# A change to a kernel

A Trainium2 kernel in raw Bass. Each change is traced through the code before it is run; then its result is given, and at the end why.

## The inputs

From the reference program:

~~~python
D_MODEL = 1024
BATCH = 1
SEQ = 1024
DEPTH = 2
GLA_HEADS = 4
GLA_DK = 32
GLA_DV = 64
GLA_RANK = 16
GLA_GATE_TEMP = 16.0
DIFF_HEADS = 4
DIFF_HD = 64
DIFF_DV = 2 * DIFF_HD
HGRN_HEADS = 4
HGRN_DK = 64
HGRN_DV = 64
CHUNK = 16
Q_BLOCK = 128
ROPE_THETA = 10000.0
EPS = 1e-6
F_FLOOR = 1e-30
GLA_W = GLA_HEADS * GLA_DV
DIFF_W = DIFF_HEADS * DIFF_DV
HGRN_W = HGRN_HEADS * HGRN_DV
MIX_W = GLA_W + DIFF_W + HGRN_W
IN_SIZES = (
    GLA_HEADS * GLA_DK, GLA_HEADS * GLA_DK, GLA_W, GLA_W, GLA_RANK, GLA_RANK,
    DIFF_HEADS * 2 * DIFF_HD, DIFF_HEADS * 2 * DIFF_HD, DIFF_W, DIFF_W,
    HGRN_HEADS * HGRN_DK, HGRN_HEADS * HGRN_DK, HGRN_HEADS * HGRN_DK, HGRN_W, HGRN_W,
)
IN_W = sum(IN_SIZES)
DEPTH_2 = 1
CHUNK_2 = 64
PLE_DIM = 256
D_MIX = D_MODEL
D_CONV = D_MIX // 2
D_LRU = D_MIX - D_CONV
CONV_HEADS = 8
LRU_HEADS = 8
LRU_HEAD_DIM = D_LRU // LRU_HEADS
CONV_WIDTH = 31
LRU_CONV_WIDTH = 4
LRU_C = 8.0
N_GROUPS = 4
EXPERTS_PER_GROUP = 8
TOP_K = 2
def setup_inputs(seed=0):
    out = dict(first_inputs(seed))
    for name, value in second_inputs(seed + 1).items():
        if name != "x":
            out[name + "_2"] = value
    return out
def setup_inputs(seed=0):
    import zlib
    import numpy as np
    out = dict(_drawn_inputs(seed))
    spreads = {}
    factors = {'conv_dw_b_2': 3.787,
     'conv_ln_g_2': 3.069,
     'conv_ln_b_2': 5.168,
     'lru_b_r_2': 46.23,
     'lru_b_i_2': 29.845,
     'b_group_2': 5.073,
     'b_expert_2': 5.536,
     'g_ple_2': 8.0,
     'g_ple_proj_2': 3.886}
    for name, (base, spread) in spreads.items():
        noise = np.random.default_rng([zlib.crc32(name.encode()), seed]).standard_normal(out[name].shape)
        drawn = base * np.exp(spread * noise) if base else spread * noise
        out[name] = __import__('jax').numpy.asarray(drawn.astype(out[name].dtype))
    for name, factor in factors.items():
        out[name] = (out[name] * factor).astype(out[name].dtype)
    return out
~~~

## The kernel

This version passes the check below. Parts that the changes do not touch are left out, as marked.

~~~python
from contextlib import ExitStack
import math
import numpy as np
import concourse.bass as bass
from concourse import mybir
F32 = mybir.dt.float32
I32 = mybir.dt.int32
U32 = mybir.dt.uint32
ALU = mybir.AluOpType
ACT = mybir.ActivationFunctionType
AX = mybir.AxisListType
P = 128
D = 1024
SEQ = 1024
DEPTH = 2
KT = D // P
TT = SEQ // P
HALF = 512
EPS = 1e-6
F_FLOOR = 1e-30
GLA_HEADS, GLA_DK, GLA_DV, GLA_RANK, GATE_TEMP = 4, 32, 64, 16, 16.0
DIFF_HEADS, DIFF_HD = 4, 64
# ... lines 23 to 28 left out
C_PRE, C_BA, C_GLAN, C_HGRNN, C_LB, C_FLAG, C_DN, C_N = 0, 8, 10, 11, 12, 16, 17, 18
R_POST, R_LQ, R_LINIT, R_N = 0, 1024, 1280, 1282
S_LQ, S_LINIT, S_N = 0, 256, 258
K_ID, K_H, K_COS, K_SIN, K_LM, K_NH, K_EPS, K_N = 0, 128, 256, 1280, 2304, 3200, 3201, 3202
# ... lines 33 to 36 left out
    def wait(self, eng, key):
        eng.wait_ge(self.sem, self.order[key])
    def all(self, eng):
        eng.wait_ge(self.sem, len(self.order))
class Chain:
    def __init__(self, eng, sem):
        self.eng, self.sem, self.n = eng, sem, 0
    def did(self, ins):
        self.n += 1
        ins.then_inc(self.sem, 1)
        return self.n
    def wait(self, n=None):
        self.eng.wait_ge(self.sem, self.n if n is None else n)
    def link(self, ins):
        self.did(ins)
        self.wait()
def rsqrt_of_mean(nc, chain, out, total, n, minus_half):
    chain.link(nc.gpsimd.tensor_scalar(out, total, 1.0 / n, EPS, ALU.mult, ALU.add))
    return nc.gpsimd.tensor_tensor(out, out, minus_half, ALU.pow)
# ... lines 56 to 58 left out
        last = nc.scalar.activation(to[32 * j:32 * j + 32], src[other:other + 32], ACT.Copy, scale=1.0 if j % 2 else -1.0)
    return last
def layer_front(nc, S, tag, x_tile, col, hT, K, wv_dram, rows, cols, vt, small, first_loads, params, roots):
    with ExitStack() as ctx:
        sb = lambda name, shape, dt=F32: ctx.enter_context(nc.sbuf_tensor(tag + name, shape, dt))
# ... lines 64 to 78 left out
        with nc.Block() as block:
# ... lines 80 to 129 left out
            def _(dve):
                if params:
                    dve.wait_ge(params[2], 48)
                for t in range(TT):
# ... lines 134 to 138 left out
                    root = (rstd if roots is None else roots)[:, t:t + 1]
# ... lines 140 to 191 left out
def gated_scans(nc, S, ctx, tag, l, w_in, wa2, wt, s_w, hT, vt, gt, qk, y_dram, K, cols):
# ... lines 193 to 206 left out
    banks = list(head)
# ... lines 208 to 211 left out
    sb = lambda name, shape, dt=F32: ctx.enter_context(nc.sbuf_tensor(tag + name, shape, dt))
# ... lines 213 to 217 left out
    G = sb("gs_G", [P, NU, 2, TT])
# ... lines 219 to 303 left out
    def tensor(pe):
# ... lines 305 to 335 left out
        def scores(u, v, g):
# ... lines 337 to 340 left out
            for i in range(4):
                at = (4 * f + i) * P
# ... lines 343 to 425 left out
    def norm_root(act, u, vt):
# ... lines 427 to 430 left out
        nc.scalar.activation(rt[:], slot("n", u, vt)[:].rearrange("p a n -> p (a n)"), ACT.Sqrt, scale=1.0 / GLA_DV,
                             bias=K[:, K_EPS:K_EPS + 1]).then_inc(n_root.sem, 1)
# ... lines 433 to 537 left out
        last = nc.vector.tensor_tensor(half(yo, f), half(yo, f), half(rt[:], f), ALU.mult)
        if f == 1:
            last.then_inc(y_done.sem, 1)
    def vector(dve):
        c = Chain(dve, s_chain)
        V = nc.vector
# ... lines 544 to 599 left out
        def states(u):
# ... lines 601 to 609 left out
            for i in range(TT - 1):
                for d in range(2):
                    n = i if d == 0 else TT - 1 - i
                    j, at = where(d, n)
# ... lines 614 to 635 left out
        def finish(u):
            for vt in range(units[u]["nv"]):
                m = fin.index((u, vt))
                o_sq.wait(dve, (u, vt))
                gain = cols[:, C_GLAN:C_GLAN + 1] if u == 0 else cols[:, C_HGRNN:C_HGRNN + 1]
                gno = (0, 2, 3)[u] + vt
                bank_read.wait(dve, (f"g{gno}", 1))
                if m:
                    dve.wait_ge(s_yo, 16 * m)
                V.scalar_tensor_tensor(yo, slot("o", u, vt)[:].rearrange("p a n -> p (a n)"), gain, gate[:, gno % 2],
                                       ALU.mult, ALU.mult).then_inc(o_used.sem, 1)
                if u + 1 < NU and vt == units[u]["nv"] - 1:
                    prepare(u + 1)
                if m < len(fin) - 1:
                    n_root.wait(dve, (u, vt))
                    c.link(V.reciprocal(rt[:], rt[:]))
                    o_used.wait(dve, (u, vt))
                    V.tensor_tensor(yo, yo, rt[:], ALU.mult).then_inc(y_done.sem, 1)
# ... lines 654 to 699 left out
    last = fin[-1]
# ... lines 701 to 710 left out
def layer_attend(nc, S, ctx, tag, scans, wqk_dram, w_out, x_tile, x_out, hT, vt, gt, qk01, small, y_dram, post_dram, K, roots):
    N = len(ATT_STEPS)
    turns = [(h, w, f) for h in range(2, 4) for w in range(2) for f in range(2)]
    sb = lambda name, shape, dt=F32: ctx.enter_context(nc.sbuf_tensor(tag + name, shape, dt))
# ... lines 715 to 737 left out
    s_s, s_m, s_e, s_w2, s_t2, s_wT, s_pv, s_y, s_yt, s_ye, s_c = (
# ... lines 739 to 758 left out
    with nc.Block() as block:
# ... lines 760 to 785 left out
        def _(pool):
# ... lines 787 to 791 left out
            for g in range(END + 1):
# ... lines 793 to 796 left out
                at = product_at(g)
# ... lines 798 to 899 left out
        def _(act):
# ... lines 901 to 912 left out
            def exponentials(g, c):
# ... lines 914 to 916 left out
                nc.scalar.activation(e[:, g % 2, c, :], ps_s[c], ACT.Exp,
                                     bias=st[:, g, c:c + 1], scale=DIFF_HD ** -0.5,
                                     accum_out=st[:, g, 2 + c:3 + c]).then_inc(s_e, 1)
            for g in range(END):
# ... lines 921 to 925 left out
                if 6 <= g < N + 6:
# ... lines 927 to 929 left out
                    if ha < 2:
                        to = y01[:, ha, ia * P:(ia + 1) * P]
                    else:
                        to = y23[:, ia % 2, ha - 2, :]
# ... lines 934 to 1026 left out
def bass_stack(nc, d, roots):
    x_all = nc.dram_tensor("x_layers", [DEPTH + 1, SEQ, D], F32, kind="Internal").ap()
    y_dram = nc.dram_tensor("mixed", [KT, P, SEQ], F32, kind="Internal").ap()
    with ExitStack() as ctx:
        sb = lambda name, shape, dt=F32: ctx.enter_context(nc.sbuf_tensor(name, shape, dt))
        K = sb("consts", [P, K_N])
# ... lines 1033 to 1046 left out
        for l in range(DEPTH):
            sems, tag = [], "uv"[l] + "_"
            def S(name):
                sems.append(nc.alloc_semaphore(name=tag + name))
                return sems[-1]
            with ExitStack() as lctx:
                sb = lambda name, shape, dt=F32: lctx.enter_context(nc.sbuf_tensor(tag + name, shape, dt))
                hT = sb("hT", [P, KT, SEQ])
# ... lines 1055 to 1079 left out
CT = D_CONV // P
CONV_W, LRU_W, LRU_C = 31, 4, 8.0
N_GROUPS, PER_GROUP = 4, 8
N_EXP = N_GROUPS * PER_GROUP
D_EXP = 512
FT = D_EXP // P
PLE = 256
# ... lines 1087 to 1092 left out
N_SLOTS = (N_PASS + N_OVER) * P
# ... lines 1094 to 1096 left out
ARENA = 20 * 2048
A_Y = CT * (CONV_W - 1 + SEQ) + CT * (LRU_W - 1 + SEQ)
A_X = A_Y + 2 * CT * SEQ
R2_FFN, R2_B, R2_PLE, R2_PROJ, R2_FIN, R2_N = 0, 1024, 1060, 2084, 3108, 4132
(K2_ONE, K2_MEAN, K2_TRI, K2_REV, K2_REVG, K2_E, K2_O, K2_TOK, K2_EPS, K2_REVC, K2_EC, K2_BASE, K2_CAP, K2_ERM, K2_I, K2_THR, K2_N) = (
    0, 128, 256, 384, 416, 420, 452, 468, 476, 477, 478, 479, 607, 735, 863, 991, 991 + N_SLOTS // P + 1)
def mixer(nc, S, arena, x_tile, w_dram, wr_dram, w_out_dram, hT, K, K2, cols, params, roots, zero, clear_extra):
# ... lines 1104 to 1115 left out
    with ExitStack() as ctx:
        sb = lambda name, shape, dt=F32: ctx.enter_context(nc.sbuf_tensor(name, shape, dt))
        taken = [0]
        def take(*shape):
            n = math.prod(shape)
            flat = arena[:, taken[0]:taken[0] + n]
            taken[0] += n
            if len(shape) == 1:
                return flat
            if len(shape) == 2:
                return flat.rearrange("p (a b) -> p a b", b=shape[1])
            return flat.rearrange("p (a b c) -> p a b c", b=shape[1], c=shape[2])
# ... lines 1128 to 1140 left out
        w_out = arena[:, 0:KT * D]
# ... lines 1142 to 1162 left out
        bank = lambda b: pp[use_no[b] % 4]
# ... lines 1164 to 1184 left out
        with nc.Block() as block:
# ... lines 1186 to 1211 left out
            def _(pool):
# ... lines 1213 to 1215 left out
                for tap in range(1, CONV_W):
# ... lines 1217 to 1219 left out
                    ins = nc.gpsimd.tensor_tensor(cb[:, j], cb[:, j], prod[:, tap % 3], ALU.add)
# ... lines 1221 to 1225 left out
            def _(pe):
                def turn(t):
                    normed(pe, t)
                    if t >= 2:
                        pe.wait_ge(h_ready, t - 1)
                    for k in range(KT):
                        last = nc.tensor.transpose(p_t[:, t % 2, k, :], xn[:, t % 4, k * P:(k + 1) * P], ident)
                    last.then_inc(x_turned, 1)
# ... lines 1234 to 1281 left out
            def _(act):
                def products(taps):
                    j = POOL_TILE
                    for tap in taps:
# ... lines 1286 to 1290 left out
                        to = prod[:, tap % 3] if tap else cb[:, j]
# ... lines 1292 to 1309 left out
                def conv_bias(j):
# ... lines 1311 to 1315 left out
                    nc.scalar.activation(cb[:, j], src, ACT.Identity,
                                         bias=cols[:, C2_CB + j:C2_CB + j + 1]).then_inc(c_ready.sem, 1)
                def short_bias(j):
                    lconv.wait(act, j)
                    nc.scalar.activation(xr[:, j], short_out(j), ACT.Identity,
                                         bias=cols[:, C2_LCB + j:C2_LCB + j + 1]).then_inc(xr_ready.sem, 1)
# ... lines 1322 to 1363 left out
                for j in tiles:
                    for w in range(2):
                        for f in range(2):
# ... lines 1367 to 1369 left out
                            nc.scalar.activation(half((ra, ia)[w][:, j], f), bank(b)[:], ACT.Sigmoid,
                                                 bias=cols[:, col:col + 1]).then_inc(gate_read.sem, 1)
                act.wait_ge(s_nl, 1)
                for j in tiles:
                    gate_read.wait(act, ("w", j, 0, 1))
                    nc.scalar.activation(th[:, j], ra[:, j], ACT.Tanh, scale=sp_[:, 3, j:j + 1]).then_inc(s_th, 1)
                for j in tiles:
                    act.wait_ge(s_th, j + 1)
                    nc.scalar.activation(ra[:, j], ra[:, j], ACT.Exp, scale=sp_[:, 5, j:j + 1]).then_inc(s_a, 1)
                for j in tiles:
                    nc.scalar.activation(th[:, j], th[:, j], ACT.Sqrt, scale=-1.0).then_inc(s_rt, 1)
                evacuate("l1")
                for j in tiles:
                    act.wait_ge(s_nrm, j + 1)
                    nc.scalar.activation(cb[:, j], cb[:, j], ACT.Silu, scale=cols[:, C2_LG + j:C2_LG + j + 1],
                                         bias=cols[:, C2_LB + j:C2_LB + j + 1]).then_inc(y_conv, 1)
# ... lines 1386 to 1388 left out
            def _(dve):
# ... lines 1390 to 1397 left out
                def conv(j, taps):
                    acc = conv_out[j]
                    for tap in taps:
                        src = ub[:, j, tap:tap + SEQ]
                        if tap:
                            c.wait(marks[j])
                            ins = nc.vector.scalar_tensor_tensor(acc, src, conv_col(tap, j), acc, ALU.mult, ALU.add)
# ... lines 1405 to 1411 left out
                def short_conv(j):
# ... lines 1413 to 1418 left out
                    for tap in range(LRU_W):
                        wcol = cols[:, C2_LW + tap * CT + j:C2_LW + tap * CT + j + 1]
                        src = xb[:, j, tap:tap + SEQ]
                        if tap:
                            c.wait()
                            ins = nc.vector.scalar_tensor_tensor(acc, src, wcol, acc, ALU.mult, ALU.add)
# ... lines 1425 to 1494 left out
                for j in tiles:
# ... lines 1496 to 1498 left out
                    c.link(nc.vector.scalar_tensor_tensor(i_, ra[:, j], 1.0, i_, ALU.add, ALU.mult))
                    dve.wait_ge(s_rt, j + 1)
                    c.link(nc.vector.tensor_tensor(i_, i_, th[:, j], ALU.mult))
                    c.link(nc.vector.tensor_tensor_scan(th[:, j], ra[:, j], i_, 0.0, ALU.mult, ALU.add))
# ... lines 1503 to 1505 left out
    return ap.rearrange("p (c k) -> p k c", k=parts)
class Programs:
# ... lines 1508 to 1514 stand in the diff
        taken = [0]
        def take(*shape):
            n = math.prod(shape)
            flat = space[:, taken[0]:taken[0] + n]
            assert taken[0] + n <= space.shape[1]
            taken[0] += n
            if len(shape) == 1:
                return flat
            if len(shape) == 2:
                return flat.rearrange("p (a b) -> p a b", b=shape[1])
            return flat.rearrange("p (a b c) -> p a b c", b=shape[1], c=shape[2])
        return take
# ... lines 1527 to 1533 stand in the diff
    hT = take(2, KT, P)
    ss = sb("nr_ss", [P, TT])
    rstd = sb("nr_r", [P, TT])
# ... lines 1537 to 1551 stand in the diff
    s_x, s_xo = [S(f"nr_x{i}") for i in range(NX)], [S(f"nr_xo{i}") for i in range(NX)]
    s_op, s_x3 = S("nr_op"), S("nr_x3")
    s_w, s_sq, s_rs, s_n, s_t, s_h, s_l, s_L, s_pc, s_c = (S("nr_w"), S("nr_sq"), S("nr_rs"), S("nr_n"), S("nr_t"),
        S("nr_h"), S("nr_l"), S("nr_L"), S("nr_pool"), S("nr_chain"))
    s_a, s_a2, s_M, s_cnt = S("nr_a"), S("nr_a2"), S("nr_M"), S("nr_cnt")
    G = lambda name, *shape: sb("nr_" + name, [P, *shape])
    gm, gs, oh4, em = G("gm", TT), G("gs", TT), G("oh4", TT, 4), take(TT, N_EXP)
# ... lines 1559 to 1565 left out
    E = slice(0, N_EXP)
    sl = G("sl", 2, TT)
    gx = G("gx", 4, TT)
# ... lines 1569 to 1574 stand in the diff
        def load_x(t):
# ... lines 1576 to 1582 stand in the diff
        sp.dma_start(wr[:], wr_dram).then_inc(s_w, 16)
        sp.dma_start(wp[:], w_ple).then_inc(s_wp, 16)
        for t in range(TT):
            sp.wait_ge(s_x3, t + 1)
            sp.dma_start(x3_dram[t * P:(t + 1) * P, :], xt[:, t % NX, :]).then_inc(s_xo[t % NX], 16)
            if t + NX < TT:
                sp.wait_ge(s_xo[t % NX], 16 * (t // NX + 1))
                sp.wait_ge(s_sq, t + 1)
                sp.wait_ge(s_n, t + 1)
# ... lines 1592 to 1598 stand in the diff
                act.wait_ge(s_sq, t)
            nc.scalar.activation(sq[:], xt[:, t % NX, :], ACT.Square, accum_out=ss[:, t:t + 1]).then_inc(s_sq, 1)
            act.wait_ge(s_et, t + 1)
            nc.scalar.activation(pT[:, t].rearrange("p k c -> p (k c)"), pl[1][:, 0:PLE], ACT.Copy).then_inc(s_ec, 1)
# ... lines 1603 to 1640 stand in the diff
        for k in range(KT):
            for f in range(2):
                last = nc.tensor.matmul(p_op[:, f * HALF:(f + 1) * HALF], y_of(k)[:, t * P:(t + 1) * P],
                                        w_out[:, k, f * HALF:(f + 1) * HALF], start=(k == 0), stop=(k == KT - 1))
        last.then_inc(s_op, 1)
    def turn(pe, t):
        pe.wait_ge(s_n, t + 1)
        if t:
            pe.wait_ge(s_h, t)
        for k in range(KT):
            last = nc.tensor.transpose(ps[:, k, :], xn[:, t % 2, k * P:(k + 1) * P], K[:, K_ID:K_ID + P])
        last.then_inc(s_t, 1)
    def embed_turn(pe, t):
        if t == 0:
            pe.wait_ge(s_pe, 16)
        else:
            pe.wait_ge(s_ec, t)
        for k in range(KP):
            last = nc.tensor.transpose(pl[1][:, k * P:(k + 1) * P], pt_[:, t, k * P:(k + 1) * P], K[:, K_ID:K_ID + P])
        last.then_inc(s_et, 1)
    def embed(pe, t):
        if t == 0:
            pe.wait_ge(s_wp, 16)
        if t >= 2:
            pe.wait_ge(s_esc, t - 1)
        pe.wait_ge(s_ec, t + 1)
        for k in range(KP):
            for f in range(2):
# ... lines 1669 to 1682 stand in the diff
            product(pe, t)
            if t:
                turn(pe, t - 1)
# ... lines 1686 to 1697 stand in the diff
        nc.tensor.matmul(pt[:, 1, 0:TT * N_EXP], K2[:, K2_ONE:K2_ONE + P], flat, start=True, stop=True)
        for t in range(TT):
            last = nc.tensor.matmul(pl[0][E, 0:1], M[:, t, :], K2[:, K2_ONE:K2_ONE + 1], start=(t == 0), stop=(t == TT - 1))
        last.then_inc(s_cnt, 1)
        embed(pe, 2)
        pe.wait_ge(s_cmp, 1)
        nc.tensor.matmul(pl[0][:, 64:64 + N_EXP], K2[E, K2_ONE:K2_ONE + P], cmpT[E, :], start=True, stop=True)
        nc.tensor.matmul(pl[1][E, 0:1], cmpT[E, :], K2[E, K2_ONE:K2_ONE + 1], start=True, stop=True).then_inc(s_rank, 1)
        pe.wait_ge(s_oh, 2)
        nc.tensor.matmul(pl[0][:, 0:N_EXP], K2[E, K2_BASE:K2_BASE + P], ohT[E, :], start=True, stop=True)
        nc.tensor.matmul(pl[0][:, 64:64 + N_EXP], K2[E, K2_CAP:K2_CAP + P], ohT[E, :], start=True, stop=True)
        nc.tensor.matmul(pl[0][:, 128:128 + N_EXP], K2[E, K2_ERM:K2_ERM + P], ohE[E, :], start=True, stop=True).then_inc(s_tab, 1)
# ... lines 1710 to 1727 stand in the diff
            dve.wait_ge(s_l, t - 1)
# ... lines 1729 to 1735 stand in the diff
            nc.vector.tensor_tensor(xt[:, t % NX, :], p_op[:], xt[:, t % NX, :], ALU.add).then_inc(s_x3, 1)
            if t:
                turned(dve, t - 1)
# ... lines 1739 to 1743 left out
            nc.vector.scalar_tensor_tensor(xn[:, t % 2, :].rearrange("p (k c) -> p k c", c=P), by_part(xt[:, t % NX, :], KT),
                                           rstd[:, t:t + 1], by_part(gain, KT), ALU.mult, ALU.mult).then_inc(s_n, 1)
# ... lines 1746 to 1750 left out
        dve.wait_ge(s_L, TT)
        V = nc.vector
# ... lines 1753 to 1775 left out
        V.tensor_tensor(M[:], oh[:, 0], oh[:, 1], ALU.add).then_inc(s_M, 1)
# ... lines 1777 to 1788 left out
        V.tensor_scalar(ohT[E, :], pl[0][E, 64:64 + N_EXP], K2[E, K2_EC:K2_EC + 1], None, ALU.is_equal).then_inc(s_oh, 1)
# ... lines 1790 to 1792 left out
        V.tensor_copy(R["order"], pl[0][:, 128:128 + N_EXP]).then_inc(R["ordered"], 1)
# ... lines 1794 to 1822 left out
        V.tensor_tensor(in_row[:], wide(at[:], P), down(K2[:, K2_I:K2_I + P], P), ALU.is_equal).then_inc(s_lists, 1)
# ... lines 1824 to 1830 left out
        V.tensor_copy(idx[:], pl[1][:, 0:NB]).then_inc(s_idx, 1)
# ... lines 1832 to 1851 left out
class Ahead:
    PLACE, TILES, WEIGHT_AT, ROWS_AT = 2048, 2, 14, 12
    def __init__(self, S, arena, x_dram, w_gate, rows_dram):
        at = lambda place, n: arena[:, place * self.PLACE:place * self.PLACE + n]
# ... lines 1856 to 1858 left out
        self.s_w, self.s_x, self.s_rows = [S("fn_w0"), S("fn_w1")], [S(f"fn_x{i}") for i in range(self.TILES)], S("fn_rows")
        self.x_dram, self.w_gate, self.rows_dram = x_dram, w_gate, rows_dram
    def load(self, sp, place_free):
# ... lines 1862 to 1866 left out
        for t in range(self.TILES):
            sp.dma_start(self.xt[t], self.x_dram[t * P:(t + 1) * P, :]).then_inc(self.s_x[t], 16)
        place_free(self.ROWS_AT + 1)
        for to, at in ((self.ple_gain, R2_PLE), (self.final_gain, R2_FIN)):
            sp.dma_start(to, self.rows_dram[:, at:at + D].broadcast_to([P, D])).then_inc(self.s_rows, 16)
def experts(nc, S, arena, w1, w3, w2, hf_dram, y_slots, R, idx, K, K2, y_of, w_out, ahead, routing):
    NR = 20
# ... lines 1874 to 1879 left out
    at = {key: i for i, key in enumerate(loads)}
    with ExitStack() as ctx:
        sb = lambda name, shape, dt=F32: ctx.enter_context(nc.sbuf_tensor(name, shape, dt))
        PLACE = KT * D_EXP // 2
        ring = arena[:, 0:NR * PLACE].rearrange("p (a n) -> p a n", n=PLACE)
# ... lines 1885 to 1892 left out
        p_1 = ctx.enter_context(nc.psum_tensor("ex_p1", [P, D_EXP], F32))
# ... lines 1894 to 1896 left out
        p_y = ctx.enter_context(nc.psum_tensor("ex_py", [P, D], F32))
        s_ring = [S(f"ex_w{i}") for i in range(NR)]
        s_g, s_o = [S("ex_g0"), S("ex_g1")], [S("ex_o0"), S("ex_o1")]
# ... lines 1900 to 1907 stand in the diff
        w13 = lambda n, j, k: ring[:, place(n, j, k // 4), k % 4 * D_EXP:(k % 4 + 1) * D_EXP]
        w2_ = lambda n, k, f: ring[:, place(n, 2, k // 2), k % 2 * D + f * HALF:k % 2 * D + (f + 1) * HALF]
        with nc.Block() as block:
            @block.sync
            def _(sp):
                route.sync(sp)
                sp.wait_ge(R["ordered"], 1)
                ids = {}
                for i, (n, j, p) in enumerate(loads):
                    if n not in ids:
                        r = RANK_ORDER[n]
                        ids[n] = sp.value_load(R["order"][0:1, r:r + 1], min_val=0, max_val=N_EXP - 1)
                    if i == FREE:
# ... lines 1921 to 1926 stand in the diff
                        if was == 2:
                            sp.wait_ge(y_part, 2 * last_pass[m] + before + 1)
                        else:
                            sp.wait_ge(h_part, 4 * last_pass[m] + 2 * was + before + 1)
                    part = slice(p * PLACE, (p + 1) * PLACE)
                    sp.dma_start(ring[:, i % NR, :], (w1, w3, w2)[j](ids[n])[:, part]).then_inc(s_ring[i % NR], 16)
# ... lines 1933 to 1938 left out
                ahead.load(sp, lambda p: place_free(max(i for i in range(len(loads)) if i % NR == p)))
            @block.gpsimd
            def _(pool):
                def gather(b):
                    if b == 0:
                        pool.wait_ge(s_idx, 1)
                        for t in range(2):
                            pool.wait_ge(s_st[t], 16 * TT // 2)
                    if b >= 2:
                        pool.wait_ge(x_turned, b - 1)
                    nc.gpsimd.indirect_dma_start(xe[:, b % 2, :], None, hf_dram,
                                                 bass.IndirectOffsetOnAxis(ap=idx[:, b:b + 1], axis=0)).then_inc(s_g[b % 2], 16)
# ... lines 1951 to 1954 left out
            def _(pe):
                def arrived(n, j, p):
                    i = at[n, j, p]
                    pe.wait_ge(s_ring[i % NR], 16 * (i // NR + 1))
# ... lines 1959 to 2000 left out
                route.tensor(pe)
                turn_x(0)
                for b in range(N_PASS):
# ... lines 2004 to 2008 left out
                    else:
                        route.embedded(pe)
# ... lines 2011 to 2013 left out
            def _(act):
                def copy_x(b):
                    act.wait_ge(x_turned, b + 1)
# ... lines 2017 to 2024 stand in the diff
                        act.wait_ge(h_mul, b)
                    nc.scalar.activation(sil[:], p_1[:], ACT.Silu).then_inc(h_act, 1)
                    if b + 1 < N_PASS:
                        copy_x(b + 1)
# ... lines 2029 to 2031 left out
                    nc.scalar.activation(hidT[:, b % 2], p_t, ACT.Copy).then_inc(h_read, 1)
                    if b:
                        act.wait_ge(y_read, b)
                        act.dma_start(y_slots(b - 1), ye[:, (b - 1) % 2]).then_inc(s_o[(b - 1) % 2], 16)
                act.wait_ge(y_read, N_PASS)
                act.dma_start(y_slots(N_PASS - 1), ye[:, (N_PASS - 1) % 2]).then_inc(s_o[(N_PASS - 1) % 2], 16)
# ... lines 2038 to 2056 left out
def extra_blocks(nc, S, arena, sems, w1, w3, w2, hf_dram, y_slots, idx, K, over):
    with ExitStack() as ctx:
        sb = lambda name, shape, dt=F32: ctx.enter_context(nc.sbuf_tensor(name, shape, dt))
        taken = [0]
        def take(n, inner=None):
            flat = arena[:, taken[0]:taken[0] + n]
            taken[0] += n
            return flat.rearrange("p (k n) -> p k n", n=inner) if inner else flat
# ... lines 2065 to 2079 left out
        s_i, s_t, s_r, s_h, s_a, s_m, s_y, s_e, s_o = (S("xb_i"), S("xb_t"), S("xb_r"), S("xb_h"),
# ... lines 2081 to 2084 left out
        with nc.If(n_over > 0):
            with nc.Fori(0, N_OVER) as o:
                with nc.If(n_over > o):
                    with nc.Block() as block:
                        @block.sync
                        def _(sp):
# ... lines 2091 to 2094 left out
                            sp.wait_ge(s_e, 1)
                            sp.dma_start(y_slots(o + N_PASS), ye[:]).then_inc(s_o, 16)
# ... lines 2097 to 2126 left out
                        def _(act):
                            act.wait_ge(s_t, 1)
                            nc.scalar.activation(xT[:], p_x[:], ACT.Copy).then_inc(s_r, 1)
# ... lines 2130 to 2132 left out
                            nc.scalar.activation(hidT[:], p_t[:], ACT.Copy).then_inc(s_r, 1)
                        @block.vector
                        def _(dve):
# ... lines 2136 to 2139 left out
                            dve.wait_ge(s_y, 1)
                            nc.vector.tensor_copy(ye[:], p_y[:]).then_inc(s_e, 1)
                    nc.all_engine_barrier()
# ... lines 2143 to 2149 stand in the diff
        taken = [0]
        def take(*shape):
            n = math.prod(shape)
            flat = arena[:, taken[0]:taken[0] + n]
            taken[0] += n
            if len(shape) == 1:
                return flat
            if len(shape) == 2:
                return flat.rearrange("p (a b) -> p a b", b=shape[1])
            return flat.rearrange("p (a b c) -> p a b c", b=shape[1], c=shape[2])
        wg, xt, em = ahead.wg, ahead.xt + [take(D) for _ in range(NB - 2)], take(NB, D)
        y = take(NB, 2, D)
# ... lines 2162 to 2167 stand in the diff
        p_g = [ctx.enter_context(nc.psum_tensor(f"fn_pg{i}", [P, D], F32)) for i in range(2)]
        s_w = ahead.s_w
        two = lambda n: [S(f"fn_{n}0"), S(f"fn_{n}1")]
        s_x, s_o = ahead.s_x + [S(f"fn_x{i}") for i in range(2, NB)], two("o")
        s_y = [ctx.enter_context(nc.semaphore(f"fn_y{i}")) for i in range(NB)]
        s_e = [S(f"fn_e{i}") for i in range(NB)]
# ... lines 2174 to 2178 left out
        with nc.Block() as block:
            @block.sync
            def _(sp):
                def load(t):
                    if t >= NB:
                        sp.wait_ge(s_f, t - NB + 1)
                    if t >= len(ahead.xt):
                        sp.dma_start(xt[t % NB], x_dram[t * P:(t + 1) * P, :]).then_inc(s_x[t % NB], 16)
                    sp.dma_start(em[:, t % NB], em_dram[t * P:(t + 1) * P, :]).then_inc(s_e[t % NB], 16)
                for t in range(TT):
# ... lines 2189 to 2194 stand in the diff
                def gather(t):
                    if t >= NB:
                        pool.wait_ge(s_ad, t - NB + 1)
                    for n in range(2):
                        nc.gpsimd.indirect_dma_start(y[:, t % NB, n, :], None, y_dram, bass.IndirectOffsetOnAxis(
                            ap=R["slots"][:, n, t:t + 1], axis=0)).then_inc(s_y[t % NB], 16)
                for t in range(NB):
                    gather(t)
                for n, t in norms:
                    squared.wait(pool, (n, t))
                    rsqrt_of_mean(nc, c, rs[:, n, t:t + 1], ss[:, n, t:t + 1], D, K[:, P:P + 1]).then_inc(s_rs, 1)
                    if n == 0 and t + NB < TT:
                        gather(t + NB)
            @block.tensor
            def _(pe):
                def turn(t):
                    pe.wait_ge(s_n, t + 1)
                    if t >= 2:
                        pe.wait_ge(s_r, t - 1)
                    for k in range(KT):
                        last = nc.tensor.transpose(p_t[t % 2][:, k, :], xn[:, t % 2, k * P:(k + 1) * P], ident)
                    last.then_inc(s_t, 1)
# ... lines 2217 to 2231 left out
            def _(act):
# ... lines 2233 to 2239 left out
                def turned(t):
# ... lines 2241 to 2243 left out
                    nc.scalar.activation(xT[:, t % 2], p_t[t % 2][:], ACT.Copy).then_inc(s_r, 1)
# ... lines 2245 to 2248 left out
                for t in range(TT):
# ... lines 2250 to 2260 left out
                    act.dma_start(out_dram[t * P:(t + 1) * P, :], fo[:, t % 2]).then_inc(s_o[t % 2], 16)
# ... lines 2262 to 2264 left out
            def _(dve):
                c = Chain(dve, s_c)
                V = nc.vector
                def front(t):
                    x = xt[t % NB]
                    dve.wait_ge(s_x[t % NB], 16 * (t // NB + 1))
                    dve.wait_ge(s_y[t % NB], 32 * (t // NB + 1))
                    c.link(V.scalar_tensor_tensor(x, y[:, t % NB, 0], R["gates"][:, 0, t:t + 1], x, ALU.mult, ALU.add))
                    V.scalar_tensor_tensor(x, y[:, t % NB, 1], R["gates"][:, 1, t:t + 1], x, ALU.mult, ALU.add).then_inc(s_ad, 1)
# ... lines 2274 to 2277 left out
                    V.scalar_tensor_tensor(xn[:, t % 2], x, rs[:, 0, t:t + 1], ahead.ple_gain,
                                           ALU.mult, ALU.mult).then_inc(s_n, 1)
                dve.wait_ge(ahead.s_rows, 32)
                front(0)
                front(1)
                for t in range(TT):
                    if t + 2 < TT:
# ... lines 2285 to 2290 stand in the diff
                    dve.wait_ge(s_x5, t + 1)
                    root_ready.wait(dve, (1, t))
                    if t >= 2:
                        dve.wait_ge(s_o[t % 2], 16 * (t // 2))
                    V.scalar_tensor_tensor(fo[:, t % 2], x, rs[:, 1, t:t + 1], ahead.final_gain,
                                           ALU.mult, ALU.mult).then_inc(s_f, 1)
def second_block(nc, d, x_dram, roots, out):
    hf = nc.dram_tensor("hf", [SEQ, D], F32, kind="Internal").ap()
    x3 = nc.dram_tensor("x_mixed", [SEQ, D], F32, kind="Internal").ap()
    y_slots = nc.dram_tensor("slot_results", [N_SLOTS, D], F32, kind="Internal").ap()
    em_dram = nc.dram_tensor("ple_embed", [SEQ, D], F32, kind="Internal").ap()
    tile_of = lambda ap: (lambda t: ap[t * P:(t + 1) * P, :])
    with ExitStack() as ctx:
        sems = []
        def S(name):
            s = ctx.enter_context(nc.semaphore(name))
            sems.append(s)
            return s
        sb = lambda c, name, shape, dt=F32: c.enter_context(nc.sbuf_tensor(name, shape, dt))
        K2 = sb(ctx, "consts2", [P, K2_N])
# ... lines 2311 to 2317 stand in the diff
        slot_rows = y_slots.rearrange("(b p) n -> b p n", p=P)
        def clear_extra(sp, sem):
            sp.dma_start(slot_rows[N_PASS:].rearrange("b p n -> p b n"),
                         zero[:].unsqueeze(1).broadcast_to([P, N_OVER, D])).then_inc(sem, 16)
        actx = ExitStack()
        arena = sb(actx, "arena", [P, ARENA])
# ... lines 2324 to 2327 left out
        with ExitStack() as m:
            hT = sb(m, "hT2", [P, KT, SEQ])
            w = d["w_in_2"]
            mixer(nc, S_early, arena, tile_of(x_dram), lambda off: w[:, off:off + P].rearrange("(k p) n -> p k n", p=P), d["wri"],
                  d["w_out_2"].rearrange("(k p) n -> p k n", p=P), hT, K, K2, cols, d, roots, zero, clear_extra)
# ... lines 2333 to 2335 left out
        y_of = lambda k: arena[:, A_Y + k * SEQ:A_Y + (k + 1) * SEQ]
        w_out = arena[:, 0:KT * D].rearrange("p (k n) -> p k n", n=D)
# ... lines 2338 to 2341 left out
        slots = lambda b: slot_rows[bass.ds(b, 1)].rearrange("o p n -> p (o n)")
        ahead = Ahead(S, arena, x3, d["w_gate"].rearrange("(k p) n -> p k n", p=P), d["rows2"])
        experts(nc, S, arena, w1, w3, w2, hf, slots, R, idx, K, K2, y_of, w_out, ahead,
# ... lines 2345 to 2351 stand in the diff
        x_all = bass_stack(nc, d, roots)
        second_block(nc, d, x_all[DEPTH], roots[:, DEPTH - 1], out.rearrange("b s d -> (b s) d"))
def constants():
# ... lines 2355 to 2358 left out
    c[:, K_EPS] = EPS
# ... lines 2360 to 2427 left out
    given.update(w_in_2=one["w_in"], w_out_2=one["w_out"], w1=one["w1"], w3=one["w3"], w2=one["w2"], w_ple=one["w_ple"],
                 w_gate=one["w_ple_gate"], p_2=one["p"][0])
# ... lines 2430 to 2436 left out
~~~

## The check

Each version is built for the chip and then run in the instruction-level simulator with its race detector on. The run must end, and the outputs must be finite and agree with the reference within bounds. A version can fail by a data race, a semaphore race, a deadlock, NaN or inf, wrong values, a read of memory that it has not written, or a refusal by the build. The simulator fills memory that was never written with NaN and refuses most reads of bytes that still belong to an earlier tile. The race detector takes semaphore waits and drains, with what follows from them, as order. Queue order serves between TensorE's matmuls and transposes, except in the row-tile case below; on another engine it does not order a compute instruction's write after an earlier compute instruction's read, whatever the distance. It also counts as data races, when nothing orders them, two engines on one PSUM bank and 32-partition quadrant, reads included; two matmuls from different row tiles of one tiling mode into one bank and quadrant; and two Pool instructions in which different Q7 cores both read or both write the same 16 partitions, the cores being counted from each operand's start partition. A wait on an engine's compute instruction covers its earlier compute instructions. Most reads of SBUF or PSUM bytes last written under another tensor's name are refused, padding included.

## Change 1, to the kernel above

~~~diff
--- before.py
+++ after.py
@@ -1508,7 +1508,7 @@
     def __init__(self, sync, gpsimd, tensor, scalar, vector, embedded, embeds_stored):
         self.sync, self.gpsimd, self.tensor, self.scalar, self.vector = sync, gpsimd, tensor, scalar, vector
         self.embedded, self.embeds_stored = embedded, embeds_stored
-def project_route(nc, S, ctx, first_half, second_half, y_of, w_out, in_row, banks, x_tile, x3_dram, hf_dram, wr_dram, p_dram, w_ple, em_dram,
+def project_route(nc, S, ctx, first_half, second_half, embed_space, y_of, w_out, in_row, banks, x_tile, x3_dram, hf_dram, wr_dram, p_dram, w_ple, em_dram,
                   rows_dram, K, K2, R, idx, s_st, s_idx):
     sb = lambda name, shape, dt=F32: ctx.enter_context(nc.sbuf_tensor(name, shape, dt))
     def taker(space):
@@ -1527,7 +1527,7 @@
     NX = 3
     xt = taker(first_half)(NX, D)
     take = taker(second_half)
-    gain, bias, proj_gain = take(D), take(N_GROUPS + N_EXP), take(D)
+    gain, bias = take(D), take(N_GROUPS + N_EXP)
     s_rows = S("nr_rows")
     sq = take(D)
     xn = take(2, D)
@@ -1537,15 +1537,9 @@
     wr = sb("nr_w", [P, KT, N_GROUPS + N_EXP])
     L = sb("nr_L", [P, TT, N_GROUPS + N_EXP])
     KP = PLE // P
-    wp = take(KP, D)
-    pt_ = take(TT, PLE)
-    pT = take(TT, KP, P)
-    em_ = take(2, D)
-    sqe = take(D)
     sse = sb("nr_sse", [P, TT])
-    rse = sb("nr_rse", [P, TT])
-    s_pe, s_wp, s_et, s_ec, s_e, s_esq, s_ers, s_esc, s_em = (S("nr_pe"), S("nr_wp"), S("nr_et"), S("nr_ec"), S("nr_e"),
-        S("nr_esq"), S("nr_ers"), S("nr_esc"), S("nr_em"))
+    s_pe, s_wp, s_et, s_ec, s_e, s_esq, s_esc = (S("nr_pe"), S("nr_wp"), S("nr_et"), S("nr_ec"), S("nr_e"),
+        S("nr_esq"), S("nr_esc"))
     s_eo = [S("nr_eo0"), S("nr_eo1")]
     p_op, ps, pl, pt = banks
     p_e = lambda t: pt[:].rearrange("p a n -> p (a n)") if t == TT - 1 else ps[:].rearrange("p k c -> p (k c)") if t % 2 else p_op[:]
@@ -1569,6 +1563,9 @@
     NB, NK = N_SLOTS // P, 2 * TT
     past, in_block, which, at = take(NK, NB + 1), take(NK, NB), G("which", NK), G("at", NK)
     s_lists, s_listed = S("nr_lists"), S("nr_listed")
+    take = taker(embed_space)
+    wp, pt_, pT = take(KP, D), take(TT, PLE), take(TT, KP, P)
+    em_, sqe = take(2, D), take(D)
     spread = lambda ap, n: ap.unsqueeze(2).broadcast_to([P, TT, n])
     across = lambda ap, n: ap.unsqueeze(1).broadcast_to([P, TT, n])
     def sync(sp):
@@ -1576,7 +1573,7 @@
             sp.dma_start(xt[:, t % NX, :], x_tile(t)).then_inc(s_x[t % NX], 16)
         load_x(0)
         load_x(1)
-        for to, at in ((gain, R2_FFN), (bias, R2_B), (proj_gain, R2_PROJ)):
+        for to, at in ((gain, R2_FFN), (bias, R2_B)):
             sp.dma_start(to, rows_dram[:, at:at + to.shape[1]].broadcast_to([P, to.shape[1]])).then_inc(s_rows, 16)
         load_x(2)
         sp.dma_start(pt_[:], p_dram.rearrange("(t p) n -> p t n", p=P)).then_inc(s_pe, 16)
@@ -1592,7 +1589,7 @@
                 load_x(t + NX)
         for j in range(NX):
             sp.wait_ge(s_xo[j], 16 * len(range(j, TT, NX)))
-    def scalar(act):
+    def scalar(act, first_copy):
         for t in range(TT):
             act.wait_ge(s_x3, t + 1)
             if t:
@@ -1603,38 +1600,38 @@
             act.wait_ge(s_n, t + 1)
             act.dma_start(hf_dram[t * P:(t + 1) * P, :], xn[:, t % 2, :]).then_inc(s_st[t % 2], 16)
         def embed_store(t):
-            act.wait_ge(s_em, t + 1)
+            act.wait_ge(s_esc, t + 1)
             act.dma_start(em_dram[t * P:(t + 1) * P, :], em_[:, t % 2, :]).then_inc(s_eo[t % 2], 16)
-        for t in range(TT):
+        def embed_out(t):
             act.wait_ge(s_e, t + 1)
             if t:
                 act.wait_ge(s_esq, t)
             nc.scalar.activation(sqe[:], p_e(t), ACT.Square, accum_out=sse[:, t:t + 1]).then_inc(s_esq, 1)
-            act.wait_ge(s_ers, t + 1)
             if t >= 2:
                 act.wait_ge(s_eo[t % 2], 16 * (t // 2))
-            nc.scalar.activation(em_[:, t % 2, :], p_e(t), ACT.Copy, scale=rse[:, t:t + 1]).then_inc(s_esc, 1)
-            if t:
-                embed_store(t - 1)
+            nc.scalar.activation(em_[:, t % 2, :], p_e(t), ACT.Copy).then_inc(s_esc, 1)
+            embed_store(t)
+        for t in range(TT - 1):
+            embed_out(t)
             if t == 2:
                 act.wait_ge(s_a, 2)
                 nc.scalar.activation(tmp4[:], tmp4[:], ACT.Exp)
                 nc.scalar.activation(gx[:, 0, :], gx[:, 0, :], ACT.Exp).then_inc(s_a2, 1)
-        embed_store(TT - 1)
+        first_copy(act)
+        embed_out(TT - 1)
     def gpsimd(pool, gather):
         c = Chain(pool, s_pc)
         for t in range(TT):
             pool.wait_ge(s_sq, t + 1)
             rsqrt_of_mean(nc, c, rstd[:, t:t + 1], ss[:, t:t + 1], D, K[:, P:P + 1]).then_inc(s_rs, 1)
+        gather(0)
+        gather(1)
+        pool.wait_ge(s_esq, TT)
+        c.link(nc.gpsimd.tensor_scalar(R["embed_roots"], sse[:], 1.0 / D, EPS, ALU.mult, ALU.add))
         for t in range(TT):
-            pool.wait_ge(s_esq, t + 1)
-            rsqrt_of_mean(nc, c, rse[:, t:t + 1], sse[:, t:t + 1], D, K[:, P:P + 1]).then_inc(s_ers, 1)
-            pool.wait_ge(s_esc, t + 1)
-            nc.gpsimd.tensor_tensor(em_[:, t % 2, :], em_[:, t % 2, :], proj_gain, ALU.mult).then_inc(s_em, 1)
-            if t == GATHER_AT:
-                gather(0)
-                gather(1)
-    GATHER_AT = 5
+            root = R["embed_roots"][:, t:t + 1]
+            c.did(nc.gpsimd.tensor_tensor(root, root, K[:, P:P + 1], ALU.pow))
+        c.wait()
     def product(pe, t):
         if t:
             pe.wait_ge(s_x3, t)
@@ -1669,14 +1666,16 @@
                 last = nc.tensor.matmul(p_e(t)[:, f * HALF:(f + 1) * HALF], pT[:, t, k, :],
                                         wp[:, k, f * HALF:(f + 1) * HALF], start=(k == 0), stop=(k == KP - 1))
         last.then_inc(s_e, 1)
+    def logit_at(t):
+        return (pl[0][:], pt[:, 0])[t % 2][:, 0:N_GROUPS + N_EXP]
     def logits(pe, t):
         if t == 0:
             pe.wait_ge(s_w, 16)
         pe.wait_ge(s_h, t + 1)
-        if t:
-            pe.wait_ge(s_L, t)
+        if t >= 2:
+            pe.wait_ge(s_L, t - 1)
         for k in range(KT):
-            last = nc.tensor.matmul(pl[0][:, 0:36], hT[:, t % 2, k, :], wr[:, k, :], start=(k == 0), stop=(k == KT - 1))
+            last = nc.tensor.matmul(logit_at(t), hT[:, t % 2, k, :], wr[:, k, :], start=(k == 0), stop=(k == KT - 1))
         last.then_inc(s_l, 1)
     def tensor(pe):
         for t in range(TT):
@@ -1686,12 +1685,13 @@
             embed_turn(pe, t)
             if t >= 2:
                 logits(pe, t - 2)
-        turn(pe, TT - 1)
         logits(pe, TT - 2)
-        logits(pe, TT - 1)
         pe.wait_ge(s_x3, TT)
         embed(pe, 0)
+        turn(pe, TT - 1)
+        logits(pe, TT - 1)
         embed(pe, 1)
+        pe.wait_ge(s_L, TT)
         pe.wait_ge(s_M, 1)
         flat = M[:].rearrange("p t e -> p (t e)")
         nc.tensor.matmul(pt[:, 0, 0:TT * N_EXP], K2[:, K2_TRI:K2_TRI + P], flat, start=True, stop=True)
@@ -1710,18 +1710,18 @@
         embed(pe, 3)
         embed(pe, 4)
         embed(pe, 5)
+        embed(pe, 6)
         pe.wait_ge(s_lists, 1)
         for m in range(NK):
             last = nc.tensor.matmul(pl[1][:, 0:NB], in_row[:, m, :], in_block[:, m, :], start=(m == 0), stop=(m == NK - 1))
         last.then_inc(s_listed, 1)
-        embed(pe, 6)
         embed(pe, 7)
         pe.wait_ge(s_esc, 6)
     def embedded(pe):
         pe.wait_ge(s_esc, TT)
     def add_bias(dve, t):
         dve.wait_ge(s_l, t + 1)
-        nc.vector.tensor_tensor(L[:, t, :], pl[0][:, 0:36], bias, ALU.add).then_inc(s_L, 1)
+        nc.vector.tensor_tensor(L[:, t, :], logit_at(t), bias, ALU.add).then_inc(s_L, 1)
     def turned(dve, t):
         dve.wait_ge(s_t, t + 1)
         if t >= 2:
@@ -1729,7 +1729,7 @@
         nc.vector.tensor_copy(hT[:, t % 2], ps[:]).then_inc(s_h, 1)
     def vector(dve):
         c = Chain(dve, s_c)
-        dve.wait_ge(s_rows, 48)
+        dve.wait_ge(s_rows, 32)
         for t in range(TT):
             dve.wait_ge(s_op, t + 1)
             dve.wait_ge(s_x[t % NX], 16 * (t // NX + 1))
@@ -1900,8 +1900,9 @@
         x_turned, x_read, h_part, h_act, h_mul, h_turned, h_read, y_part, y_read = (
             S("ex_xt"), S("ex_xr"), S("ex_hd"), S("ex_ha"), S("ex_hm"), S("ex_ht"), S("ex_hr"), S("ex_yd"), S("ex_yr"))
         ident = K[:, K_ID:K_ID + P]
-        FREE = NR // 2
-        route = project_route(nc, S, ctx, arena[:, A_X:FREE * PLACE], arena[:, FREE * PLACE:NR * PLACE], y_of, w_out,
+        FREE, EMBED = NR // 2, 3 * NR // 4
+        route = project_route(nc, S, ctx, arena[:, A_X:FREE * PLACE], arena[:, FREE * PLACE:EMBED * PLACE],
+                              arena[:, EMBED * PLACE:NR * PLACE], y_of, w_out,
                               ye[:].rearrange("p a n -> p (a n)").rearrange("p (m c) -> p m c", c=P),
                               (p_y, p_x, [p_1, p_3], pair), *routing, K, K2, R, idx, s_st, s_idx)
         place = lambda n, j, p: at[n, j, p] % NR
@@ -1921,6 +1922,8 @@
                         sp.wait_ge(s_idx, 1)
                         for t in range(2):
                             sp.wait_ge(s_st[t], 16 * TT // 2)
+                    if i == EMBED:
+                        for t in range(2):
                             sp.wait_ge(route.embeds_stored[t], 16 * TT // 2)
                     if i >= NR:
                         m, was, before = loads[i - NR]
@@ -2017,8 +2020,7 @@
                     if b >= 2:
                         act.wait_ge(h_part, 4 * (b - 1))
                     nc.scalar.activation(xT[:, b % 2], p_x[:], ACT.Copy).then_inc(x_read, 1)
-                route.scalar(act)
-                copy_x(0)
+                route.scalar(act, lambda act: copy_x(0))
                 for b in range(N_PASS):
                     act.wait_ge(h_part, 4 * (b + 1))
                     if b:
@@ -2143,7 +2145,7 @@
                     for s in sems[first_sem:]:
                         nc.gpsimd.sem_clear(s)
                     nc.all_engine_barrier()
-def finish(nc, S, arena, ahead, x_dram, em_dram, y_dram, out_dram, R, K):
+def finish(nc, S, arena, ahead, x_dram, em_dram, y_dram, out_dram, rows_dram, R, K):
     NB = 4
     with ExitStack() as ctx:
         sb = lambda name, shape, dt=F32: ctx.enter_context(nc.sbuf_tensor(name, shape, dt))
@@ -2162,6 +2164,8 @@
         xn = take(2, D)
         xT = take(2, KT, P)
         sg, fo, sq = take(2, D), take(2, D), take(D)
+        proj_gain, s_pg = take(D), S("fn_pg")
+        assert taken[0] <= ahead.ROWS_AT * ahead.PLACE
         ss = sb("fn_ss", [P, 2, TT])
         rs = sb("fn_rs", [P, 2, TT])
         p_t = [ctx.enter_context(nc.psum_tensor(f"fn_pt{i}", [P, KT, P], F32)) for i in range(2)]
@@ -2189,6 +2193,8 @@
                     if t < 2:
                         sp.wait_ge(s_y[t], 32)
                     load(t)
+                    if t == 1:
+                        sp.dma_start(proj_gain, rows_dram[:, R2_PROJ:R2_PROJ + D].broadcast_to([P, D])).then_inc(s_pg, 16)
             @block.gpsimd
             def _(pool):
                 c = Chain(pool, s_pc)
@@ -2285,6 +2291,10 @@
                         front(t + 2)
                     x = xt[t % NB]
                     dve.wait_ge(s_e[t % NB], 16 * (t // NB + 1))
+                    if t == 0:
+                        dve.wait_ge(s_pg, 16)
+                    c.link(V.scalar_tensor_tensor(em[:, t % NB], em[:, t % NB], R["embed_roots"][:, t:t + 1], proj_gain,
+                                                  ALU.mult, ALU.mult))
                     dve.wait_ge(s_sg, t + 1)
                     c.link(V.tensor_tensor(sg[:, t % 2], em[:, t % NB], sg[:, t % 2], ALU.mult))
                     V.tensor_tensor(x, x, sg[:, t % 2], ALU.add).then_inc(s_x5, 1)
@@ -2311,7 +2321,7 @@
         K = sb(ctx, "consts_b", [P, P + 1])
         R = {"slots": sb(ctx, "slots", [P, 2, TT], I32)[:], "gates": sb(ctx, "gates", [P, 2, TT])[:],
              "over": sb(ctx, "over", [P, 1 + N_OVER], I32)[:], "order": sb(ctx, "order", [P, N_EXP], I32)[:],
-             "ordered": S("expert_order")}
+             "embed_roots": sb(ctx, "embed_roots", [P, TT])[:], "ordered": S("expert_order")}
         idx = sb(ctx, "slot_idx", [P, N_SLOTS // P], I32)
         cols = sb(ctx, "cols2", [P, C2_N])
         zero = sb(ctx, "zero_row", [P, D])
@@ -2345,7 +2355,7 @@
                 (tile_of(x_dram), x3, hf, d["w_route"].rearrange("(p k) n -> p k n", p=P), d["p_2"],
                  d["w_ple"].rearrange("(k p) n -> p k n", p=P), em_dram, d["rows2"]))
         extra_blocks(nc, S, arena, sems, w1, w3, w2, hf, slots, idx, K, R["over"])
-        finish(nc, S, arena, ahead, x3, em_dram, y_slots, out, R, K)
+        finish(nc, S, arena, ahead, x3, em_dram, y_slots, out, d["rows2"], R, K)
         actx.close()
 def program(nc, d, out):
     with nc.sbuf_tensor("next_roots", [P, DEPTH, TT], F32) as roots:
~~~

### Trace

1. The diff, hunk by hunk.
- `project_route` gains `embed_space`; `proj_gain` leaves `second_half`.
- `wp, pt_, pT, em_, sqe` move to `embed_space`; `rse`, `s_ers`, `s_em` go; `s_rows` gets two DMAs.
- `scalar`: unscaled Copy into `em_`, store waits on `s_esc`, `first_copy` (`copy_x(0)`) comes before `embed_out(7)`.
- `gpsimd`: both gathers first, then `R["embed_roots"]` from `sse`.
- `logit_at(t)` alternates `pl[0]` and `pt[:, 0]`; its wait becomes `s_L >= t-1`.
- TensorE tail reordered, `s_L >= TT` added, `embed(6)` moved before `s_lists`.
- `experts`: `EMBED = 15`; the `embeds_stored` wait moves to `i == EMBED`.
- `finish`: `proj_gain`, `s_pg`, an assert, one scaling op on `em`.
- `second_block`: tensor `embed_roots`.

2. Space. `embed_space` holds 5 × 2048 = 10240 floats. The takes: `wp` 2048, `pt_` 2048, `pT` 2048, `em_` 2048, `sqe` 1024, total 9216, which fits. `second_half` shrinks by 10240 and loses 9216 + 1024 = 10240, so the old margin is kept exactly. In `finish` (NB = 4): extra `xt` 2048, `em` 4096, `y` 8192, `xn` 2048, `xT` 2048, `sg` 2048, `fo` 2048, `sq` 1024, `proj_gain` 1024, total 24576. The limit is 12 × 2048 = 24576, so the assert holds with equality.

3. Removed waits. `s_ers` ordered the Copy after the pool's root; the Copy no longer reads `rse`. It also implied Square(t) complete before Copy(t). Both only read `p_e(t)` on one engine and write different buffers. `s_esc >= n` is a wait on a Copy, which covers the earlier Square, so `embed`'s `s_esc >= t-1` still frees the bank. `em_` reuse: `act.wait_ge(s_eo[t % 2], 16 * (t // 2))`; t = 2 waits 16, t = 7 waits 48, each the previous store of that slot, with one DMA in flight per semaphore. `s_rows`: two DMAs, wait 32.

4. Logits banks. Does `logits(t)` overwrite a bank still being read? t = 0 uses `pl[0]`, t = 1 `pt[:, 0]`, t = 2 waits `s_L >= 1`, which is `add_bias(0)` on `pl[0]`. t = 7 waits `s_L >= 6`, which is `add_bias(5)` on `pt[:, 0]`. `add_bias(t)` waits `s_l >= t+1`. `pt[:, 0, 0:TT * N_EXP]` in the code shows `pt[:, 0]` is 2-D; `p_e(7)` uses D columns over `pt`, giving two 512-column banks. The later TRI matmul into `pt[:, 0]` follows `pe.wait_ge(s_L, TT)`. The definition of `pair` is left out.

5. TensorE tail. `embed(0)` writes `p_op` after `s_x3 >= 8`, the last VectorE read of `p_op`. `turn(7)` writes `ps` after `s_h >= 7`. `embed(1)` writes `ps` after `logits(7)` waited `s_h >= 8`, the copy out of turn 7. `logits(6)` now precedes `turn(7)`: it needs `s_h >= 7` (`turned(6)`, issued in VectorE trip 7, needing turn(6) from TensorE trip 7) and `s_L >= 5`. The old order already demanded `s_L >= 5` at `logits(5)`, earlier in the stream. `embed(0)` needs `s_ec >= 1`, long met. The `add_bias` call sites are left out; every TensorE wait on `s_L` before the tail end is weaker than before, and `s_M` follows `dve.wait_ge(s_L, TT)` anyway.

6. Deadlock through `first_copy`? ScalarE runs `embed_out(0..6)`, then waits `x_turned >= 1`. `turn_x(0)` comes after `route.tensor(pe)`, whose last wait is `s_esc >= 6`, met by `embed_out(5)`; `embed(7)` also needs `s_esc >= 6`. `turn_x(0)` needs `gather(0)`, which needs `s_idx` and `s_st >= 64`. The `s_st` stores are issued in ScalarE's first loop. `s_idx` follows `s_listed`, which now follows `embed(6)`, needing `s_esc >= 5`. ScalarE reaches `embed_out(4)` through `s_a >= 2` at t == 2, which the routing produces after `s_L >= 8` without any embed. The pool waits `s_esq >= 8` only after both gathers, and `embed_out(7)` needs `copy_x(0)` and `s_e >= 8`, both reachable. SP issues loads 10 to 14 after `s_idx` and `s_st`, and holds load 15 until 64 on each `s_eo`; store 7 depends on no ring load. No cycle appears.

7. `turn_x(0)` against ScalarE reads of `ps`. `ps` is `p_x`; odd embeds 1, 3, 5 use it, 7 uses `pt`. `pe.wait_ge(s_esc, 6)` covers the Copy of t = 5. `copy_x(0)` then reads `p_x` after `x_turned`. `pt` is `pair`, read by `embed_out(7)`; `route.embedded` waits `s_esc >= 8`. Its place in pass 0 (lines 2004 to 2008) is left out. Before it the first pass needs only `x_read` and weights, none depending on `embed_out(7)` cyclically, since ScalarE does that next. `p_op` (`p_y`) is read by `embed_out(6)`, which precedes `copy_x(0)`; `x_read >= 1` therefore covers it.

8. `embed(7)` writes `pt[:, 0]` and `pt[:, 1]`. Earlier readers are `add_bias(7)` and the routing's reads of the counts; `pe.wait_ge(s_lists, 1)` still precedes `embed(7)` and covers earlier VectorE instructions. `embed(6)` moved before that wait but writes `p_op`, whose last reader is Copy(4), `s_esc >= 5`.

9. Ring loads over the arena. Loads 10 to 14 overwrite `second_half` after `s_idx` and `s_st`. Its users: `gain`, `bias`, routing tiles (VectorE, covered by `s_idx`), `hT` and `in_block` (TensorE, via `s_listed` to `s_idx`), `xn` (stores, `s_st`), `sq` (Square 7 precedes `s_sq`, then `s_rs`, `s_n`). Loads 15 to 19 wait for all eight stores: store 7 follows Copy(7), which covers `sqe`, and `s_e >= 8`, which covers `wp`, `pT`, `pt_`. The early DMAs into `pt_` and `wp` land at offset 30720 and up, arena bytes that `second_half` spanned before, written before their first read through `s_pe` and `s_wp`.

10. `embed_roots` on the pool. `sse` is complete at `s_esq >= 8`. `c.link` orders the `tensor_scalar` before the eight `pow` ops, which write separate columns in place and read `K[:, P:P + 1]`. All operands start at partition 0, so each Q7 core keeps its own 16 partitions and the cross-core rule is not met. Shapes are [128, 1], SBUF only. `c.wait()` drains them; `finish` reads them in a later block.

11. `finish`. `proj_gain` occupies 23552 to 24576, just below `ROWS_AT` place 12, clear of `ple_gain`. Its DMA is issued after `sp.wait_ge(s_y[1], 32)`, and `dve.wait_ge(s_pg, 16)` precedes the read. The scaling waits on `s_e`, is linked before the `sg` product, and computes em × root × gain as before. The reload of `em` waits `s_f >= t-3`, a later VectorE instruction. Both tensor inputs and the pointer scalar start at partition 0.

12. Weighing. No step reached a fault. The riskiest new accesses are the logits into `pt[:, 0]`, closed by `pe.wait_ge(s_L, t - 1)` and `pe.wait_ge(s_L, TT)`, and the delayed `embed_out(7)`, closed by `route.embedded` and the `i == EMBED` wait. A race in omitted lines would be the likeliest surprise. The version should pass.

Verdict before the run: it passes the check (chance of passing: 80 in 100).

### Result

The version passed the check. It also gave the right result on a Trainium2 chip.

## Why change 1 passed

A near version failed with a data race:

~~~text
PsumBankConflict: PSUM bank conflict (core 0): PE WRITE(ex_p1) and the earlier DVE READ(ex_p1) both use PSUM bank 2, partitions 0-31, and nothing orders them: the earlier instruction is DVE instruction #1608 and engine PE is only synchronized with DVE instructions through #1607.
Prior Instruction I-17517 : DVE TensorTensor wait:S[nr_l]>=1 out=[dt.float32@nr_L_set:[[288, 128], [1, 36]]] in=[dt.float32@ex_p1_set:[[512, 128], [1, 36]], dt.float32@arena_set+21504:[[40960, 128], [1, 36]]] op=AluOpType.add  update:S[nr_L]++1
[cut]
~~~

From that version to this one:

~~~diff
--- before.py
+++ after.py
@@ -1668,5 +1668,5 @@
         last.then_inc(s_e, 1)
     def logit_at(t):
-        return pl[0][:, 64 * (t % 2):64 * (t % 2) + N_GROUPS + N_EXP]
+        return (pl[0][:], pt[:, 0])[t % 2][:, 0:N_GROUPS + N_EXP]
     def logits(pe, t):
         if t == 0:
~~~

The weakest place was the loosened wait in `logits`. The change relaxes it to `pe.wait_ge(s_L, t - 1)` for t >= 2, so `logits(t)` may run while `add_bias(t-1)` still reads the previous result. The rule comes from the Trainium skill, "PSUM — Partial Sum Buffer": two engines on one bank and quadrant collide even at disjoint columns; the check counts the same.

The near version kept both results in one tensor, `pl[0][:, 64 * (t % 2):64 * (t % 2) + N_GROUPS + N_EXP]`: columns 0 to 35 and 64 to 99 of `ex_p1`, one bank. Its message names the read, I-17517, which waits `nr_l >= 1`, reads 36 columns of `ex_p1` and writes `nr_L`: `add_bias(0)`. The TensorE write into bank 2 is cut from the message; it is likely `logits(1)`, which has no `s_L` wait. Before the change, `pe.wait_ge(s_L, t)` held `logits(1)` until `add_bias(0)` finished.

This version returns `(pl[0][:], pt[:, 0])[t % 2]`, two separate tensors, so odd tiles leave the bank of `ex_p1`. Tile t shares a bank only with tiles of its own parity, the latest before it being t-2, and `s_L >= t-1` is the completion of `add_bias(t-2)`. The added `pe.wait_ge(s_L, TT)` covers `add_bias(7)` before the next matmul into `pt[:, 0]`. Message and skill agree; the chip run also gave the right result.

The trace in hindsight. Step 4 decided it, pairing each logits write with the `add_bias` two tiles back on the same bank. One step is false in a detail. Step 10 says "Shapes are [128, 1]", but the `tensor_scalar` on `R["embed_roots"]` and `sse[:]` works on [128, 8]; only the `pow` operands are [128, 1]. Step 5 is loosely worded where it says "every TensorE wait on `s_L` before the tail end is weaker than before": that holds for the waits inside `logits`, while the added `pe.wait_ge(s_L, TT)` asks 8 where the old maximum was 7. Steps 4, 5, 7 and 8 rested on left-out lines: the definition of `pair`, the `add_bias` call sites, the place of `route.embedded`, the routing's reads of the counts. The result settles those doubts.

To carry over. When a change loosens a wait to double-buffer a matmul output that another engine reads, check that the two buffers lie in different PSUM banks (or quadrants), not in different columns of one bank. Then recount that the new wait value is the completion of the last reader of that same bank.
